# A change to a kernel

A Trainium2 kernel in raw Bass. Each change is traced through the code before it is run; then its result is given, and at the end why.

## The inputs

From the reference program:

~~~python
D_MODEL = 1024
BATCH = 1
SEQ = 1024
DEPTH = 1
DEC_BATCH = 1
DEC_SEQ = 256
PAST_LEN = 128
D_MIX = D_MODEL
HY_WIDTH = D_MIX // 2
HY_STREAMS = 3
SHORT_CONV = 3
FILT_BANDS = 16
FILT_EMB = 1 + 2 * FILT_BANDS
FILT_HIDDEN = 64
DECAY_TARGET = 1e-2
FAST_DECAY_PCT = 0.3
SLOW_DECAY_PCT = 1.5
N_HEADS = 8
QK_NOPE = 64
QK_ROPE = 32
QK_DIM = QK_NOPE + QK_ROPE
V_DIM = 64
MLA_WIDTH = N_HEADS * V_DIM
Q_LORA = 256
KV_LORA = 128
ROPE_THETA = 10000.0
Q_BLOCK = 128
D_FF = 4 * D_MODEL
PLE_DIM = 256
EPS = 1e-6
IN_COLS = HY_STREAMS * HY_WIDTH + Q_LORA + KV_LORA + QK_ROPE
kernel_name = "hymba_hyena_mla_encoder"
F32 = jnp.float32
~~~

The reference program's inputs, by name, type and shape:

~~~text
x_prompt: float32 [1, 1024, 1024]
x_sample: float32 [1, 256, 1024]
p_prompt: float32 [1, 1, 1024, 256]
p_sample: float32 [1, 1, 256, 256]
attn_norm_w: float32 [1, 1024]
w_in: float32 [1, 1024, 1952]
conv_w: float32 [1, 3, 1536]
conv_b: float32 [1, 1536]
filt_w1: float32 [1, 33, 64]
filt_b1: float32 [1, 64]
filt_freq: float32 [1, 64]
filt_w2: float32 [1, 64, 64]
filt_b2: float32 [1, 64]
filt_w3: float32 [1, 64, 1024]
filt_bias: float32 [1, 512]
q_a_norm_w: float32 [1, 256]
w_q_b: float32 [1, 256, 768]
kv_a_norm_w: float32 [1, 128]
w_kv_b: float32 [1, 128, 1024]
q_norm_w: float32 [1, 96]
k_norm_w: float32 [1, 96]
hy_out_norm_w: float32 [1, 512]
mla_out_norm_w: float32 [1, 512]
w_out: float32 [1, 1024, 1024]
mlp_norm_w: float32 [1, 1024]
w_mlp1: float32 [1, 1024, 4096]
w_mlp2: float32 [1, 4096, 1024]
w_ple_gate: float32 [1, 1024, 1024]
w_ple_proj: float32 [1, 256, 1024]
ple_norm_w: float32 [1, 1024]
~~~

## The kernel

This version passes the check below. Parts that the changes do not touch are left out, as marked.

~~~python
import math
from contextlib import ExitStack
import numpy as np
import concourse.bass as bass
from concourse import mybir
F32 = mybir.dt.float32
F32R = mybir.dt.float32r
ALU = mybir.AluOpType
ACT = mybir.ActivationFunctionType
AX = mybir.AxisListType
P = 128
D = 1024
LP, LS = 1024, 256
T = LP + LS
KD = D // P
HW = 512
CT = HW // P
NH, ROPE, QK = 8, 32, 96
EPS = 1e-6
BANK = 512
TOKENS = [(0, 512), (512, 512), (1024, 256)]
TZ = T + 1
SEG = [(0, 0, LP), (LP + 1, LP, LS)]
B_IN = 0
B_ATT = B_IN + 16
B_OUT = B_ATT + 7
B_MLP = B_OUT + 8
B_PLE = B_MLP + 64
B_GATE = B_PLE + 2
B_END = B_GATE + 8
J_IN = 0
# ... lines 32 to 35 left out
J_PLE = J_MLP + 96
J_GATE = J_PLE + 8
# ... lines 38 to 51 left out
        self.eng, self.sem, self.start, self.count = eng, sem, 0, 0
# ... lines 53 to 55 left out
    def settle(self, but=0):
# ... lines 57 to 61 left out
        self.before, self.per = self.start + self.count, per
# ... lines 63 to 66 left out
def build(nc, A, OUT):
    with ExitStack() as ctx:
        def sem(name):
            return ctx.enter_context(nc.semaphore(name))
# ... lines 71 to 73 left out
        def at(name, cols, offset, dt=F32, parts=P):
            assert offset % 32 == 0 and offset + 4 * cols <= SLAB - 32, (name, offset + 4 * cols)
            return nc.alloc_sbuf_tensor_at(name, [parts, cols], dt, offset=BASE + offset)
        TB, GB = 4 * T, 4 * BANK
        PRM, LSUM, NMAX, CON, RING = 0, 384, 704, 736, 1760
        R1 = RING + 6 * 4096
        R2 = R1 + 16 * TB
        ZB = -(-CT * 4 * TZ // 32) * 32
        R3 = R2 + 2 * ZB
        R4 = R3 + 4 * TB
# ... lines 84 to 92 left out
        ones, ident = con[:, 0:P], con[:, P:2 * P]
        wst = [at(f"wst{s}", 1024, RING + 4096 * s) for s in range(2)]
        wh = [at(f"wh{s}", 1024, RING + 4096 * (2 + s), F32R) for s in range(2)]
        wl = [at(f"wl{s}", 1024, RING + 4096 * (4 + s), F32R) for s in range(2)]
        def tok(t, k):
            return t[:, k * T:(k + 1) * T]
        def par(name, k=0):
            return prm[:, PCOL[name] + k:PCOL[name] + k + 1]
        SMALL = R4 + 8 * TB
# ... lines 102 to 104 left out
        kroot = at("kroot", 80, SMALL + 832)
        kinvt = at("kinvt", 80, SMALL + 1152)
# ... lines 107 to 133 left out
        tb = at("tb", 8 * BANK, R2 + ZB)
        tab = [yg[:, 0:1024], at("tab1", 1024, R2 + ZB + 16384)]
        kfr = [at("kfr0", 3 * BANK, R3 + 2048), at("kfr1", 3 * BANK, R3 + 10240)]
        quad = at("quad", 2 * BANK, R3 + 16384)
        ct = tb[:, 3 * BANK:8 * BANK]
        yt = at("yt", 4 * T, R3)
        om = zc
# ... lines 141 to 157 stand in the diff
        oc = at("oc", 256, R3 + 3 * TB + 3328, parts=64)
        krow = at("krow", P, R3, parts=80)
        kscale = [at("kscale0", T, R3), at("kscale1", T, R2), at("kscale2", T, R2 + 3 * TB)]
# ... lines 161 to 181 left out
        dsq, dss, drc, dt = [at(n, T, R3 + k * TB) for k, n in enumerate(["dsq", "dss", "drc", "dt"])]
        X = at("X", KD * T, R4)
# ... lines 184 to 192 left out
        def acc(j):
            s = j % 2 * 3 * BANK
            return ps[:, s:s + T]
        def bank(k, n=BANK):
            return ps[:, k * BANK:k * BANK + n]
        def sub(t, k):
            return t[:, k * P:(k + 1) * P]
# ... lines 200 to 206 stand in the diff
        w_hi, w_lo = sem("w_hi"), sem("w_lo")
        mm_done, acc_free = sem("mm_done"), sem("acc_free")
# ... lines 209 to 223 left out
        zf_mm, p_ready, inv_mm, inv_ev, hy_done = [sem(n) for n in ("zf_mm", "p_ready", "inv_mm", "inv_ev", "hy_done")]
        kv_sq, kv_var, kvf_ready, rows_out, kvb_in = [
            sem(n) for n in ("kv_sq", "kv_var", "kvf_ready", "rows_out", "kvb_in")]
        lat_n, lat_hi, lat_lo, lat_out, latr_out, lq_out = [
            sem(n) for n in ("lat_n", "lat_hi", "lat_lo", "lat_out", "latr_out", "lq_out")]
        lq_sq, lq_ev, epsq_ready, ys_out, y_in, gated = [
            sem(n) for n in ("lq_sq", "lq_ev", "epsq_ready", "ys_out", "y_in", "gated")]
        wk_in, wk_hi, wk_lo, wv_in, wv_hi, wv_lo, lk_in, latr_in = [
# ... lines 232 to 237 stand in the diff
        kscale_in = [sem(f"kscale_in{n}") for n in range(3)]
        pq_mm, c_sq, c_f, c_hi, c_lo = [sem(n) for n in ("pq_mm", "c_sq", "c_f", "c_hi", "c_lo")]
        qs_mm, qs_ev, rinv_ready, half_ready = [sem(n) for n in ("qs_mm", "qs_ev", "rinv_ready", "half_ready")]
        v_mm, v_hi, v_lo = sem("v_mm"), sem("v_hi"), sem("v_lo")
# ... lines 242 to 253 left out
        pp_sq, sig_used, y_done, y_out = sem("pp_sq"), sem("sig_used"), sem("y_done"), sem("y_out")
# ... lines 255 to 287 left out
        def _(sp):
# ... lines 289 to 380 left out
            sp.dma_start(A["lat"][0], x1c[:, 0:T]).then_inc(latr_out, 16)
# ... lines 382 to 384 left out
            sp.dma_start(x1c[:, 0:T], A["kvd"].broadcast_to([P, T])).then_inc(kvb_in, 16)
# ... lines 386 to 393 left out
            sp.wait_ge(acc_free, J_IN + 11)
            sp.dma_start(A["lat"][1], hraw[:, 0:T]).then_inc(lq_out, 16)
# ... lines 396 to 401 left out
            sp.wait_ge(acc_free, J_IN + 12)
            sp.dma_start(A["lat"][2], hraw[:, 0:T]).then_inc(lq_out, 16)
            load_att(B_ATT)
            sp.wait_ge(hy_done, 1)
# ... lines 406 to 413 stand in the diff
            def store_gated(c):
# ... lines 415 to 430 stand in the diff
            load_key_scale(0)
            load_key_scale(1)
            load_att(B_ATT + 1)
            store_gated(3)
            load_key_scale(2)
            load_att(B_ATT + 2)
# ... lines 437 to 452 left out
            sp.wait_ge(rows_ready, 3)
            sp.dma_start(A["hyd"].rearrange("a (t p) -> (a t) p", p=P), hyf[:, :]).then_inc(rows_out, 16)
            sp.wait_ge(n_lo, CT)
            for k in range(CT):
                sp.wait_ge(n_sq, k + 1)
                sp.dma_start(tok(X, k), tok(A["xT"], k)).then_inc(x_in[k], 16)
            sp.wait_ge(rows_out, 48)
            sp.wait_ge(c_f, 48)
            sp.dma_start(rhy[:, :], A["hyd"].broadcast_to([P, T])).then_inc(kscale_in[2], 16)
# ... lines 462 to 464 left out
            for k in range(CT, KD):
                sp.dma_start(tok(X, k), tok(A["xT"], k)).then_inc(x_in[k], 16)
            sp.wait_ge(rows_ready, 4)
# ... lines 468 to 477 left out
            for k in range(2):
                sp.dma_start(pst[k][:, :], tok(A["pT"], k)).then_inc(pst_in, 16)
            load_next(B_PLE, B_PLE % 2)
            load_next(B_PLE + 1, (B_PLE + 1) % 2)
# ... lines 482 to 491 stand in the diff
            def split(b, free=None, landed=None):
                act.wait_ge(w_loaded[b % 2], 16 * (b // 2 + 1) if landed is None else landed)
                if free is not None:
                    act.wait_ge(*free)
                fn(wh[b % 2][:, :], wst[b % 2][:, :], ACT.Copy).then_inc(w_hi, 1)
            def split_in(i, per, b, free):
                split(b, free, i * (8 * per) + 16 * (b // 2 + 1))
            def split_att(b, free=None):
                act.wait_ge(w_loaded[b % 2], 16 * (b // 2 + 1))
                if free is not None:
                    act.wait_ge(*free)
                fn(wh[b % 2][:, 0:BANK], wst[b % 2][:, 0:BANK], ACT.Copy).then_inc(w_hi, 1)
            def x_hi_part(k):
                act.wait_ge(x_in[k], 16)
                fn(tok(XH, k), tok(xraw, k), ACT.Identity, scale=par("attn_norm", k)).then_inc(x_hi, 1)
            def token_sums(t):
                act.wait_ge(xt_in[t % 5], 16 * (t // 5 + 1))
                fn(xt[t % 5][:, :], xt[t % 5][:, :], ACT.Square, accum_out=xsum[:, t:t + 1]).then_inc(x_sum, 1)
# ... lines 510 to 518 left out
            def middle_tap(i):
                act.wait_ge(acc_free, J_IN + i + 1)
                c, u = part(i)
                if u == 0 and c:
                    act.wait_ge(z_mul, c)
                if i > 12:
                    act.wait_ge(gated, i - 12)
                fn(conv_out(i), hraw[:, 1:1 + TZ], ACT.Identity, bias=tap(i, 3), scale=tap(i, 1)).then_inc(h_lin, 1)
# ... lines 527 to 597 left out
            fn(x1c[:, 0:T].bitcast(F32R), hraw[:, 0:T], ACT.Copy).then_inc(lat_hi, 1)
            split_at(12)
            def query_latent(k):
                act.wait_ge(mm_done, J_IN + 11 + k)
                if k == 0:
                    act.wait_ge(lat_out, 32)
                else:
                    fn(kvv[:, :], spare(J_IN + 11), ACT.Copy).then_inc(lq_ev, 1)
                fn(x1c[:, 0:T], acc(J_IN + 10 + k), ACT.Square).then_inc(lq_sq, 1)
                if k:
                    act.wait_ge(lq_out, 16)
                act.wait_ge(acc_free, J_IN + 10 + k)
                fn(hraw[:, 0:T], acc(J_IN + 10 + k), ACT.Identity, scale=par("q_a", k)).then_inc(acc_free, 1)
# ... lines 611 to 617 left out
                inverse_out(u)
            query_latent(1)
# ... lines 620 to 650 stand in the diff
                    act.wait_ge(o_ev, g)
                fn(oc[:, :], ps[64:128, 6 * BANK:6 * BANK + 256], ACT.Copy).then_inc(o_cp, 1)
            def query_square(j, i):
                o, n, _, _ = CHUNK[i]
# ... lines 655 to 660 stand in the diff
            def operand_hi(j, i, key):
                o, n, _, _ = CHUNK[i]
# ... lines 663 to 669 stand in the diff
                fn(dst[:, o:o + n], cfc[step % 2][:, 0:n], ACT.Copy).then_inc(c_hi, 1)
# ... lines 671 to 678 stand in the diff
                    act.wait_ge(pv_mm, 10 * (p - 1))
                fn(vs_[p % 2][:, :].rearrange("p (t h s c) -> p t h s c", t=10, h=2, s=2)[:, ta:tb, :, 0, :],
                   bank(value_bank(p, i), n).rearrange("p (t h c) -> p t h c", t=tb - ta, h=2), ACT.Copy).then_inc(v_hi, 1)
            def prepare(j, t):
                if 1 <= t <= 3:
                    operand_hi(j, t - 1, False)
# ... lines 685 to 688 left out
                if t >= 7 and j % 2 == 0:
                    value_hi(j // 2, t - 7)
            def exponentials(n):
# ... lines 692 to 694 left out
                if n >= 2:
                    act.wait_ge(t_mm, half_count(n - 1))
# ... lines 697 to 706 stand in the diff
                    act.wait_ge(pv_mm, 30)
                fn(hsq[k][:, :], hyr[k][:, :], ACT.Square).then_inc(n_sq, 1)
            def hyena_hi(k):
# ... lines 710 to 712 left out
                fn(hyh[k][:, :], hyr[k][:, :], ACT.Identity, scale=par("hy_norm", k)).then_inc(n_hi, 1)
            def output_square(k):
# ... lines 715 to 717 left out
                for c, o, n in SEG:
                    q = k * TZ + c
# ... lines 720 to 735 stand in the diff
            for n in range(80):
                h, t, g, u = n // 10, n % 10, n // 2, n % 2
                if g >= 2 and u == 0:
                    act.wait_ge(pv_mm, g - 1)
                for k, kt, kn in halves(n):
                    act.wait_ge(t_mm, k + 1)
                    fn(pth[g % 2][:, :].rearrange("p (k q) -> p k q", k=8)[:, kt:kt + kn, u * P:(u + 1) * P],
                       bank(4 + k % 2, kn * P).rearrange("p (k q) -> p k q", k=kn), ACT.Copy).then_inc(t_hi, 1)
# ... lines 744 to 757 left out
                if n == 75:
                    act.wait_ge(turned, 3)
                    fn(hyf[:, :], bank(7, P)[0:10, :], ACT.Copy).then_inc(rows_ready, 1)
# ... lines 761 to 824 left out
            for m in range(KD):
                if m % 2 == 1:
                    split(B7 + 6 + m // 2, (mm_done, J7 + 4 + m + 1))
                if m == 2:
                    act.wait_ge(pst_in, 32)
                    for k in range(2):
                        fn(xh[6 + k], pst[k][:, :], ACT.Copy).then_inc(h_hi, 1)
                if m < 6:
                    act.wait_ge(acc_free, J7 + 4 + m + 1)
                    x_part(m)
            for m in range(KD):
                act.wait_ge(mm_done, J_PLE + m + 1)
# ... lines 837 to 839 left out
                fn(dsq[:, :], acc(J_PLE + m), ACT.Square).then_inc(pp_sq, 1)
                act.wait_ge(acc_free, J_PLE + m)
                fn(pp[m], acc(J_PLE + m), ACT.Copy).then_inc(acc_free, 1)
# ... lines 843 to 846 left out
            for m in range(KD):
                j = J_GATE + m
                if m == 0:
                    side_root(1, D)
                act.wait_ge(mm_done, j + 1)
                act.wait_ge(acc_free, j)
                if m:
# ... lines 854 to 860 stand in the diff
        def _(pool):
            G = nc.gpsimd
# ... lines 863 to 867 left out
            def operand_lo(j, i, key):
# ... lines 869 to 871 left out
                hi, lo = (kh, kl) if key else (qh, ql)
                G.tensor_tensor(lo[j % 2][:, o:o + n], cfc[step % 2][:, 0:n], hi[j % 2][:, o:o + n].bitcast(F32),
                                ALU.subtract).then_inc(c_lo, 1)
            def query_scale(j):
                pool.wait_ge(qs_ev, j + 1)
# ... lines 877 to 898 left out
        def _(dve):
# ... lines 900 to 905 left out
            def split_att(b):
                dve.wait_ge(w_hi, b + 1)
                V.tensor_tensor(wl[b % 2][:, 0:BANK], wst[b % 2][:, 0:BANK], wh[b % 2][:, 0:BANK].bitcast(F32),
                                ALU.subtract).then_inc(w_lo, 1)
# ... lines 910 to 922 left out
            def scale(o, a, c):
# ... lines 924 to 959 left out
            def normed(i):
                dve.wait_ge(mm_done, J_IN + i + 1)
                if i:
                    dve.wait_ge(conv_done, conv_at(i))
                if i == 12:
                    dve.wait_ge(acc_free, J_IN + 12)
                for c, o, n in SEG:
                    tt(hraw[:, 1 + c:1 + c + n], acc(J_IN + i)[:, o:o + n], rx[:, o:o + n], ALU.mult)
                tell(acc_free)
# ... lines 969 to 1306 left out
            dve.wait_ge(mm_done, J_IN + 13)
# ... lines 1308 to 1317 left out
            V.tensor_tensor(wkl[:, :], wkr[:, :], wkh[:, :].bitcast(F32), ALU.subtract).then_inc(wk_lo, 1)
            def gate(c):
# ... lines 1320 to 1329 left out
                tell(gated)
            gate(0)
# ... lines 1332 to 1354 stand in the diff
            def query(j, i):
                o, n, _, _ = CHUNK[i]
                step = operand_step(j, i, False)
                dve.wait_ge(c_sq, 3 * j + i + 1)
                if step >= 2:
                    dve.wait_ge(c_lo, step - 1)
                V.tensor_tensor(cfc[step % 2][:, 0:n], bank(query_bank(j, i), n), tabq[:, o:o + n], ALU.mult
                                ).then_inc(c_f, 1)
            def query_sums(j):
                dve.wait_ge(qs_mm, j + 1)
                V.scalar_tensor_tensor(qms[:, j % 2 * 10:j % 2 * 10 + 10], bank(7, 10), 1.0 / QK, epsq[:, :],
                                       ALU.mult, ALU.add).then_inc(qs_ev, 1)
            def key(j, i):
                o, n, _, _ = CHUNK[i]
                p, e = j // 2, j % 2
                rows = slice(64 * e, 64 * e + 64)
                step = operand_step(j, i, True)
                dst = cfc[step % 2]
                scale_ = kscale[kscale_at(j)]
                if i == 0:
                    dve.wait_ge(kscale_in[kscale_at(j)], 16 * (j // 2 if j and j % 2 == 0 else j // 2 + 1))
                if step >= 2:
                    dve.wait_ge(c_lo, step - 1)
                V.tensor_tensor(dst[0:64, 0:n], om[rows, p * TZ + om_col(o):p * TZ + om_col(o) + n],
                                scale_[rows, o:o + n], ALU.mult)
                V.tensor_tensor(dst[64:128, 0:n], kroped[64:128, o:o + n], scale_[64:128, o:o + n],
                                ALU.mult).then_inc(c_f, 1)
            def value_lo(p, i):
                o, n, ta, tb = CHUNK[i]
                v5 = vs_[p % 2][:, :].rearrange("p (t h s c) -> p t h s c", t=10, h=2, s=2)
                dve.wait_ge(v_hi, 3 * p + i + 1)
                V.tensor_tensor(v5[:, ta:tb, :, 1, :], bank(value_bank(p, i), n).rearrange("p (t h c) -> p t h c", t=tb - ta, h=2),
                                v5[:, ta:tb, :, 0, :].bitcast(F32), ALU.subtract).then_inc(v_lo, 1)
# ... lines 1388 to 1396 left out
            def output(g):
# ... lines 1398 to 1400 left out
                V.tensor_tensor(om[64 * (h % 2):64 * (h % 2) + 64, c:c + 256],
                                bank(6, 256)[0:64, :], oc[:, :], ALU.add).then_inc(o_ev, 1)
# ... lines 1403 to 1415 left out
            def hyena_add(k):
# ... lines 1417 to 1419 left out
                V.tensor_tensor(hsq[0][:, :], hsq[0][:, :], hsq[k][:, :], ALU.add).then_inc(mix_add, 1)
            def hyena_lo(k):
# ... lines 1422 to 1439 stand in the diff
                h, t, g, u = n // 10, n % 10, n // 2, n % 2
                for k, kt, kn_ in halves(n):
                    dve.wait_ge(t_hi, k + 1)
                    q = (slice(None), slice(kt, kt + kn_), slice(u * P, (u + 1) * P))
                    V.tensor_tensor(ptl[g % 2][:, :].rearrange("p (k q) -> p k q", k=8)[q],
                                    bank(4 + k % 2, kn_ * P).rearrange("p (k q) -> p k q", k=kn_),
                                    pth[g % 2][:, :].rearrange("p (k q) -> p k q", k=8)[q].bitcast(F32),
                                    ALU.subtract).then_inc(t_lo, 1)
# ... lines 1448 to 1499 left out
            def hyena_residual(m):
                j = J_HY + m
                dve.wait_ge(mm_done, j + 1)
                if m == 0:
                    dve.wait_ge(kscale_in[2], 64)
                V.tensor_tensor(prod[m % 2][:, :], acc(j), rhy[:, :], ALU.mult).then_inc(acc_free, 1)
                dve.wait_ge(acc_free, j + 1)
                dve.wait_ge(x_in[m], 32)
                V.tensor_tensor(tok(X, m), tok(X, m), prod[m % 2][:, :], ALU.add).then_inc(res_ready, 1)
            def mla_residual(m):
                j = J_MLA + m
                dve.wait_ge(mm_done, j + 1)
                dve.wait_ge(res_ready, m + 1)
                V.tensor_tensor(tok(X, m), tok(X, m), acc(j), ALU.add).then_inc(acc_free, 1)
                dve.wait_ge(acc_free, j + 1)
# ... lines 1515 to 1521 left out
            V.tensor_scalar(ovar[:, :], ovar[:, :], 1.0 / HW, EPS, ALU.mult, ALU.add).then_inc(norm_var, 1)
            dve.wait_ge(norm_pow, 2)
            V.tensor_tensor(fac[:, :].rearrange("p (h t) -> p h t", h=NH), lsum[:, :].rearrange("p (h t) -> p h t", h=NH),
                            per_head(opow), ALU.mult).then_inc(o_fac, 1)
            hyena_residual(1)
            split(B_OUT + 2, B_OUT % 2)
            hyena_residual(2)
            hyena_residual(3)
# ... lines 1530 to 1543 stand in the diff
            split(B_OUT + 5, (B_OUT + 1) % 2)
            def x_part(k, scale=None):
                n = KD + k + 1 if scale is not None else 2 * KD + k + 1
                dve.wait_ge(n_hi, n)
                if scale is None:
                    V.tensor_tensor(xl[k], tok(X, k), xh[k].bitcast(F32), ALU.subtract).then_inc(n_lo, 1)
# ... lines 1550 to 1552 left out
            def add_square(m, ready):
                dve.wait_ge(*ready)
                if m % KD == 0:
                    V.tensor_copy(dss[:, :], dsq[:, :]).then_inc(n_sum, 1)
                else:
                    dve.wait_ge(n_sum, m)
                    V.tensor_tensor(dss[:, :], dss[:, :], dsq[:, :], ALU.add).then_inc(n_sum, 1)
# ... lines 1560 to 1622 left out
            for m in range(KD):
                if m:
# ... lines 1625 to 1634 stand in the diff
        def _(pe):
            mm = nc.tensor.matmul
            def passes(out, terms, first=True, last=True):
                n = len(terms)
                for k, ((ah, al), (bh, bl)) in enumerate(terms):
                    mm(out, ah, bh, start=first and k == 0, stop=False)
                    mm(out, ah, bl, start=False, stop=False)
                    ins = mm(out, al, bh, start=False, stop=last and k == n - 1)
                return ins
            def weights_ready(b):
                pe.wait_ge(w_lo, b + 1)
            def slot_ready(j):
                if not (isinstance(j, int) and j < 2):
                    pe.wait_ge(acc_free, j - 1)
            def linear(j, jslot, slot, subs, xs, waits=(), first=True, last=True, aside={}):
                if first:
                    slot_ready(j)
                for k, (s, (xh, xl)) in enumerate(zip(subs, xs)):
                    if waits:
                        pe.wait_ge(*waits[k])
                    for a, b in ((wh, xh), (wh, xl), (wl, xh)):
                        for o, n in TOKENS:
                            ins = mm(acc(jslot)[:, o:o + n], sub(a[slot], s), b[:, o:o + n],
                                     start=(first and k == 0 and a is wh and b is xh),
                                     stop=(last and k == len(subs) - 1 and a is wl))
                    if last and k == len(subs) - 1:
                        ins.then_inc(mm_done, 1)
                    for step in aside.get(k, ()):
                        step()
# ... lines 1664 to 1748 left out
            def kv_sums():
                pe.wait_ge(kv_sq, 1)
                for t in range(10):
                    mm(spare(J_IN + 9)[:, t:t + 1], sub(x1c, t), ones[:, 0:1], start=False, stop=False)
            def query_latent_sums(k):
                pe.wait_ge(lq_sq, k + 1)
                for t in range(10):
                    mm(spare(J_IN + 11 + k)[:, t:t + 1], sub(x1c, t), ones[:, 0:1], start=False, stop=False)
            def key_piece(q):
# ... lines 1758 to 1790 stand in the diff
                if i == 1:
                    pe.wait_ge(filt_lin, 2)
                linear(J_IN + i, J_IN + i, (B_IN + i) % 2, range(KD), xs, waits,
# ... lines 1794 to 1827 left out
            def first_units(k):
                if k == 1:
                    kv_turn()
                if k == 3:
                    pe.wait_ge(rows_ready, 1)
# ... lines 1833 to 1838 left out
            def last_units(k):
                if k == 0:
                    units(10)
# ... lines 1842 to 1860 stand in the diff
                if i == 0:
                    weights_ready(B_ATT + j // 2 * 2)
                    if j:
                        pe.wait_ge(c_f, 6 * j)
# ... lines 1865 to 1871 stand in the diff
                    s_ = 2 * e + k
                    for a, b in ((wh, LH), (wh, LL), (wl, LH)):
                        ins = mm(bank(query_bank(j, i), n), sub(a[w], s_), b[:, k * T + o:k * T + o + n],
                                 start=(k == 0 and a is wh and b is LH), stop=(k == 1 and a is wl))
                ins.then_inc(pq_mm, 1)
            def query_sums(j):
                if j:
# ... lines 1879 to 1885 stand in the diff
            def value(p, i):
                _, _, ta, tb = CHUNK[i]
                b = (B_ATT + 1) % 2
                vh, vl = (wvh, wvl) if p == 0 else (sub(wh[b], 0), sub(wl[b], 0))
                if i == 0:
                    if p:
                        weights_ready(B_ATT + 2 * p - 1)
                        pe.wait_ge(c_f, 12 * p + 3)
# ... lines 1894 to 1904 stand in the diff
                                   (vh[:, :], vl[:, :]))])
                ins.then_inc(v_mm, 1)
# ... lines 1907 to 1917 left out
            block(10, first_units)
            block(11, middle_units)
# ... lines 1920 to 1925 stand in the diff
                    query(j, t)
                elif t == 3:
                    query_sums(j)
                elif t >= 7 and j % 2 == 0:
                    value(j // 2, t - 7)
            def scores(n):
# ... lines 1932 to 1934 left out
                else:
                    pe.wait_ge(acc_free, J_ATT)
# ... lines 1937 to 1954 left out
            def values(g):
# ... lines 1956 to 1960 left out
                if g % 10 == 0:
                    pe.wait_ge(v_lo, 3 * p + 3)
# ... lines 1963 to 1969 left out
            def hyena_sums():
                pe.wait_ge(mix_add, 3)
                pe.wait_ge(qs_ev, 8)
# ... lines 1973 to 1975 left out
            def hyena_factor_turn():
                pe.wait_ge(norm_pow, 1)
                nc.tensor.transpose(bank(7, P)[0:10, :], hpow[:, :], ident).then_inc(turned, 1)
            def output_sums(k):
                pe.wait_ge(n_sq, CT + [1, 2, 4, 3][k])
                if k == 0:
# ... lines 1982 to 1993 stand in the diff
                turn(n)
# ... lines 1995 to 2037 left out
            x2 = list(zip(xh, xl))
# ... lines 2039 to 2063 left out
            for m in range(KD):
                if m % 4 == 0:
                    weights_ready(B_PLE + m // 4)
                linear(J_PLE + m, J_PLE + m, (B_PLE + m // 4) % 2, (2 * (m % 4), 2 * (m % 4) + 1),
                       x2[6:8], [(h_lo, 33), (h_lo, 34)])
            for m in range(2):
                weights_ready(B_GATE + m)
# ... lines 2071 to 2080 stand in the diff
    for g in range(GROUPS):
        n, R = (512, 4) if g in (1, 9) else (2048, 16)
# ... lines 2083 to 2119 left out
    return feat, np.ascontiguousarray(decay, dtype=np.float32)
def rotary_tables():
# ... lines 2122 to 2125 left out
    rot = np.concatenate([c, c, -s, s])
    q = np.float32(QK ** -0.5) * np.concatenate([np.ones((64, T), np.float32), rot])
# ... lines 2128 to 2138 stand in the diff
    return w.reshape(k // P, P, m // P, P).transpose(0, 2, 1, 3)
SWAP = list(range(16, 32)) + list(range(0, 16))
# ... lines 2141 to 2197 left out
def kernel(**inputs):
# ... lines 2199 to 2204 left out
    con, con2 = selections()
# ... lines 2206 to 2219 left out
    aps = {k: nc.dram_tensor(k, v.shape, F32, kind="ExternalInput").ap()
           for k, v in arrays.items()}
    for name in ("hz", "ys"):
        aps[name] = nc.dram_tensor(name, (CT, P, T), F32, kind="Internal").ap()
    aps["lat"] = nc.dram_tensor("lat", (3, P, T), F32, kind="Internal").ap()
    aps["lk"] = nc.dram_tensor("lk", (2, P, T), F32, kind="Internal").ap()
    aps["kvd"] = nc.dram_tensor("kvd", (1, T), F32, kind="Internal").ap()
    aps["kid"] = nc.dram_tensor("kid", (NH, T), F32, kind="Internal").ap()
    aps["hyd"] = nc.dram_tensor("hyd", (1, T), F32, kind="Internal").ap()
    aps["kf"] = nc.dram_tensor("kf", (GROUPS, P, 1024), F32, kind="Internal").ap()
# ... lines 2230 to 2234 left out
~~~

## The check

Each version is built for the chip and then run in the instruction-level simulator with its race detector on. The run must end, and the outputs must be finite and agree with the reference within bounds. A version can fail by a data race, a semaphore race, a deadlock, NaN or inf, wrong values, a read of memory that it has not written, or a refusal by the build. The simulator fills memory that was never written with NaN and refuses most reads of bytes that still belong to an earlier tile.

## Change 1, to the kernel above

~~~diff
--- before.py
+++ after.py
@@ -141,17 +141,17 @@
         LH = at("LH", 3 * T, R4, F32R)
         LL = at("LL", 3 * T, R4 + 3 * TB, F32R)
         lraw = at("lraw", 2 * T, R4 + 3 * TB)
-        ksq = [at(f"ksq{k}", T, R4 + [0, 1, 3, 4][k] * TB) for k in range(4)]
+        ksq = [at(f"ksq{k}", BANK, R2 + ZB + 15392 + 2048 * k) for k in range(2)]
         wkr = at("wkr", BANK, R4 + 6 * TB)
         wkl = at("wkl", BANK, R4 + 6 * TB, F32R)
         wkh = at("wkh", BANK, R4 + 6 * TB + 2048, F32R)
         latr = at("latr", T, R4 + 7 * TB)
-        krsq = latr
+        krsq = at("krsq", T, R4)
         ctab, kroped, tabq = [at(n, T, R3 + k * TB) for k, n in enumerate(["ctab", "kroped", "tabq"])]
         cshift = ctab
-        con2 = at("con2", 48, R3 + 3 * TB)
+        con2 = at("con2", 16, R3 + 3 * TB)
         selq = con2[:, 0:1]
-        selk = [con2[:, 8 * k:8 * k + 8] for k in range(1, 6)]
+        pairsel = con2[:, 8:10]
         wvr = at("wvr", P, R3 + 3 * TB + 2304)
         wvl = at("wvl", P, R3 + 3 * TB + 2304, F32R)
         wvh = at("wvh", P, R3 + 3 * TB + 2816, F32R)
@@ -200,7 +200,7 @@
         def spare(j):
             s = j % 2 * 3 * BANK + T
             return ps[:, s:s + 10]
-        kss = bank(6, 80)
+        kss = bank(6, 10)
         prm_in, filt_in, decay_in = sem("prm_in"), sem("filt_in"), sem("decay_in")
         w_in0, w_in1 = sem("w_in0"), sem("w_in1")
         w_loaded = [w_in0, w_in1]
@@ -232,6 +232,7 @@
             sem(n) for n in ("wk_in", "wk_hi", "wk_lo", "wv_in", "wv_hi", "wv_lo", "lk_in", "latr_in")]
         tabs_in, tabq_in = sem("tabs_in"), sem("tabq_in")
         kr_t, kr_u, kr_s, kr_sq = sem("kr_t"), sem("kr_u"), sem("kr_s"), sem("kr_sq")
+        kq_mm, kq_sq, kq_sum = sem("kq_mm"), sem("kq_sq"), sem("kq_sum")
         kp_mm, kp_ev, kss_mm, kss_ev, kinvt_ready, turned, rows_ready = [
             sem(n) for n in ("kp_mm", "kp_ev", "kss_mm", "kss_ev", "kinvt_ready", "turned", "rows_ready")]
         lq_in, lq_hi, lq_lo = sem("lq_in"), sem("lq_hi"), sem("lq_lo")
@@ -406,8 +407,8 @@
             sp.dma_start(wkr[:, :], A["wk"]).then_inc(wk_in, 16)
             sp.dma_start(tok(LH, 2).bitcast(F32), A["lk"][0]).then_inc(lk_in, 16)
             sp.dma_start(tok(LL, 2).bitcast(F32), A["lk"][1]).then_inc(lk_in, 16)
+            sp.dma_start(latr[:, :], A["lat"][0]).then_inc(latr_in, 16)
             sp.dma_start(A["ys"][0], tok(yt, 3)).then_inc(ys_out, 16)
-            sp.dma_start(latr[:, :], A["lat"][0]).then_inc(latr_in, 16)
             sp.wait_ge(ys_out, 16)
             sp.dma_start(con2[:, :], A["con2"]).then_inc(tabs_in, 16)
             sp.dma_start(wvr[:, :], A["wv"]).then_inc(wv_in, 16)
@@ -415,16 +416,15 @@
                 sp.wait_ge(gated, c + 1)
                 sp.dma_start(A["hz"][c], yg[:, :]).then_inc(hz_out, 16)
             store_gated(0)
+            sp.wait_ge(lq_out, 32)
+            for k in range(2):
+                sp.dma_start(tok(lraw, k), A["lat"][1 + k]).then_inc(lq_in, 16)
             sp.dma_start(ctab[:, :], A["tabk"]).then_inc(tabs_in, 16)
             store_gated(1)
             store_gated(2)
             sp.dma_start(tabq[:, :], A["tabq"]).then_inc(tabq_in, 16)
             sp.wait_ge(hz_out, 48)
             sp.dma_start(yg[:, :], A["ys"][0]).then_inc(y_in, 16)
-            sp.wait_ge(kss_mm, 1)
-            sp.wait_ge(lq_out, 32)
-            for k in range(2):
-                sp.dma_start(tok(lraw, k), A["lat"][1 + k]).then_inc(lq_in, 16)
             sp.wait_ge(rows_ready, 2)
             sp.dma_start(A["kid"].rearrange("h (t p) -> (h t) p", p=P), krow[:, :]).then_inc(rows_out, 16)
             sp.wait_ge(rows_out, 32)
@@ -482,10 +482,13 @@
             with sp.Fori(0, 4) as i:
                 load_next(i * 2 + B_GATE, B_GATE % 2)
                 load_next(i * 2 + (B_GATE + 1), (B_GATE + 1) % 2)
-            with sp.Fori(0, KD) as m:
+            with sp.Fori(0, 7) as m:
                 sp.wait_ge(y_done, m + 1)
                 sp.dma_start(OUT[:, bass.ds(m * T, T)], X[:, bass.ds(m * T, T)]).then_inc(y_out, 16)
-            sp.wait_ge(y_out, 16 * KD)
+            for c, (o, n) in enumerate(TOKENS):
+                sp.wait_ge(y_done, 8 + c)
+                sp.dma_start(OUT[:, 7 * T + o:7 * T + o + n], X[:, 7 * T + o:7 * T + o + n]).then_inc(y_out, 16)
+            sp.wait_ge(y_out, 16 * 10)
         @block.scalar
         def _(act):
             fn = nc.scalar.activation
@@ -620,31 +623,44 @@
             split_at(14)
             middle_tap(12)
             split_at(15)
+            def key_square(t):
+                act.wait_ge(kq_mm, t + 1)
+                if t >= 2:
+                    act.wait_ge(kq_sum, t - 1)
+                fn(ksq[t % 2][:, :], bank(3 + t % 2), ACT.Square).then_inc(kq_sq, 1)
             def key_part(q):
                 pair, i = q // 3, q % 3
                 o, n = TOKENS[i]
                 act.wait_ge(kp_mm, q + 1)
-                if q == 0:
-                    act.wait_ge(hy_done, 1)
-                fn(ksq[pair][:, o:o + n], bank(6 + q % 2, n), ACT.Square)
                 c = pair * TZ + om_col(o)
                 fn(om[:, c:c + n], bank(6 + q % 2, n), ACT.Identity, scale=par("k_norm")).then_inc(kp_ev, 1)
+            act.wait_ge(hy_done, 1)
             act.wait_ge(wk_in, 16)
             fn(wkh[:, :], wkr[:, :], ACT.Copy).then_inc(wk_hi, 1)
+            act.wait_ge(latr_in, 16)
+            fn(krsq[:, :], latr[:, :], ACT.Square).then_inc(kr_sq, 1)
             middle_tap(13)
-            for q in range(8):
-                key_part(q)
+            for t in range(10):
+                key_square(t)
             act.wait_ge(wv_in, 16)
             fn(wvh[:, :], wvr[:, :], ACT.Copy).then_inc(wv_hi, 1)
+            act.wait_ge(kq_sum, 11)
+            fn(kroot[:, :], kroot[:, :], ACT.Sqrt, bias=par("eps"), scale=1.0 / QK).then_inc(kss_ev, 1)
             act.wait_ge(kr_t, 1)
             fn(cshift[64:96, :], kroped[96:128, :], ACT.Copy).then_inc(kr_u, 1)
-            fn(krsq[:, :], latr[:, :], ACT.Square).then_inc(kr_sq, 1)
-            for q in range(8, 12):
+            for q in range(6):
                 key_part(q)
+            act.wait_ge(turned, 2)
+            fn(krow[:, :], bank(0, P)[0:80, :], ACT.Copy).then_inc(rows_ready, 1)
+            split_att(B_ATT, (mm_done, J_IN + 15))
+            middle_tap(14)
+            for k in range(2):
+                act.wait_ge(lq_in, 32)
+                fn(tok(LH, k), tok(lraw, k), ACT.Copy).then_inc(lq_hi, 1)
+                for q in range(6 + 3 * k, 9 + 3 * k):
+                    key_part(q)
             act.wait_ge(kr_s, 1)
             fn(kroped[96:128, :], kroped[64:96, :], ACT.Copy).then_inc(kr_u, 1)
-            middle_tap(14)
-            split_att(B_ATT, (mm_done, J_IN + 15))
             def output_lo(g):
                 act.wait_ge(pv_mm, g + 1)
                 if g:
@@ -655,6 +671,8 @@
                 act.wait_ge(pq_mm, 3 * j + i + 1)
                 if j and i == 0:
                     act.wait_ge(qs_mm, j)
+                if j == 0 and i == 0:
+                    act.wait_ge(gated, 3)
                 if j == 1 and i == 0:
                     act.wait_ge(c_f, 6)
                 fn((qsq1 if j else qsq0)[:, o:o + n], bank(query_bank(j, i), n), ACT.Square).then_inc(c_sq, 1)
@@ -663,7 +681,7 @@
                 step = operand_step(j, i, key)
                 act.wait_ge(c_f, step + 1)
                 if step == 0:
-                    act.wait_ge(mm_done, J_IN + 16)
+                    act.wait_ge(kp_mm, 12)
                 if j >= 2 and step == 6 * j:
                     act.wait_ge(s_mm, 10 * (j - 1))
                 dst = (kh if key else qh)[j % 2]
@@ -671,8 +689,6 @@
             def value_hi(p, i):
                 o, n, ta, tb = CHUNK[i]
                 act.wait_ge(v_mm, 3 * p + i + 1)
-                if p == 0 and i == 0:
-                    act.wait_ge(kss_mm, 1)
                 if p == 1 and i == 0:
                     act.wait_ge(gated, CT)
                 if p >= 2 and i == 0:
@@ -697,10 +713,6 @@
                 fn(ex[n % 2][:, 0:w], ps[:, n % 2 * 1024:n % 2 * 1024 + w], ACT.Exp,
                    bias=nmax[:, n % 2:n % 2 + 1], scale=rinv[:, h % 2 * 10 + t:h % 2 * 10 + t + 1],
                    accum_out=lsum[:, h * 10 + t:h * 10 + t + 1]).then_inc(s_exp, 1)
-            act.wait_ge(kss_mm, 1)
-            fn(kroot[:, :], kss, ACT.Sqrt, bias=par("eps"), scale=1.0 / QK).then_inc(kss_ev, 1)
-            act.wait_ge(turned, 2)
-            fn(krow[:, :], bank(7, P)[0:80, :], ACT.Copy).then_inc(rows_ready, 1)
             def hyena_square(k):
                 act.wait_ge(hz_in[k], 16)
                 if k == 0:
@@ -720,16 +732,16 @@
                     ins = fn(osq[k][:, o:o + n], om[:, q:q + n], ACT.Square)
                 ins.then_inc(n_sq, 1)
             for i in range(3):
-                value_hi(0, i)
-            act.wait_ge(lq_in, 32)
-            for k in range(2):
-                fn(tok(LH, k), tok(lraw, k), ACT.Copy).then_inc(lq_hi, 1)
-            for i in range(3):
                 query_square(0, i)
-            for i in range(3):
-                operand_hi(0, i, True)
-            for i in range(3):
-                operand_hi(0, i, False)
+            operand_hi(0, 0, True)
+            operand_hi(0, 1, True)
+            value_hi(0, 0)
+            operand_hi(0, 2, True)
+            operand_hi(0, 0, False)
+            value_hi(0, 1)
+            operand_hi(0, 1, False)
+            operand_hi(0, 2, False)
+            value_hi(0, 2)
             act.wait_ge(qs_mm, 1)
             middle_tap(15)
             exponentials(0)
@@ -854,7 +866,12 @@
                     act.wait_ge(sig_used, m)
                 else:
                     act.wait_ge(n_sum, 2 * KD)
-                fn(dsq[:, :], acc(j), ACT.Sigmoid).then_inc(acc_free, 1)
+                if m < 7:
+                    fn(dsq[:, :], acc(j), ACT.Sigmoid).then_inc(acc_free, 1)
+                else:
+                    for c, (o, n) in enumerate(TOKENS):
+                        act.wait_ge(mm_done, j + 1 + c)
+                        fn(dsq[:, o:o + n], acc(j)[:, o:o + n], ACT.Sigmoid).then_inc(acc_free, 1)
                 if m < 6:
                     split(B_GATE + 2 + m, (mm_done, j + 1))
         @block.gpsimd
@@ -1332,23 +1349,40 @@
             normed(13)
             lows(15)
             left_tap(13)
+            def key_total(t):
+                dve.wait_ge(kq_sq, t + 1)
+                V.tensor_reduce(kroot[:, :].rearrange("p (h t) -> p h t", h=NH)[:, :, t],
+                                ksq[t % 2][:, :].rearrange("p (h d) -> p h d", h=NH), AX.X, ALU.add).then_inc(kq_sum, 1)
+            key_total(0)
             right_tap(13)
+            for t in range(1, 5):
+                key_total(t)
             gate(1)
+            for t in range(5, 10):
+                key_total(t)
+            dve.wait_ge(kss_mm, 1)
+            dve.wait_ge(kq_sum, 10)
+            by_head = kroot[:, :].rearrange("p (h t) -> p h t", h=NH)
+            V.scalar_tensor_tensor(by_head, kss.unsqueeze(1).broadcast_to([P, NH, 10]), 0.25, by_head, ALU.mult, ALU.add
+                                   ).then_inc(kq_sum, 1)
             dve.wait_ge(latr_in, 16)
             dve.wait_ge(tabs_in, 32)
             V.scalar_tensor_tensor(kroped[:, :], latr[:, :], par("kr_norm"), ctab[:, :], ALU.mult, ALU.mult
                                    ).then_inc(kr_t, 1)
+            dve.wait_ge(kss_ev, 1)
+            V.reciprocal(kinvt[:, :], kroot[:, :]).then_inc(kinvt_ready, 1)
+            normed(14)
             dve.wait_ge(wv_hi, 1)
             V.tensor_tensor(wvl[:, :], wvr[:, :], wvh[:, :].bitcast(F32), ALU.subtract).then_inc(wv_lo, 1)
             dve.wait_ge(kr_u, 1)
             V.tensor_tensor(kroped[64:96, :], kroped[64:96, :], cshift[64:96, :], ALU.add).then_inc(kr_s, 1)
-            normed(14)
+            split_att(B_ATT)
             left_tap(14)
             right_tap(14)
             gate(2)
-            split_att(B_ATT)
-            dve.wait_ge(kss_ev, 1)
-            V.reciprocal(kinvt[:, :], kroot[:, :]).then_inc(kinvt_ready, 1)
+            for k in range(2):
+                dve.wait_ge(lq_hi, k + 1)
+                V.tensor_tensor(tok(LL, k), tok(lraw, k), tok(LH, k).bitcast(F32), ALU.subtract).then_inc(lq_lo, 1)
             dve.wait_ge(tabq_in, 16)
             scale(tabq[:, :], tabq[:, :], par("q_norm"))
             st.settle()
@@ -1422,18 +1456,17 @@
                 dve.wait_ge(n_hi, k + 1)
                 V.scalar_tensor_tensor(hyl[k], hyr[k][:, :], par("hy_norm", k), hyh[k][:, :].bitcast(F32),
                                        ALU.mult, ALU.subtract).then_inc(n_lo, 1)
-            for i in range(3):
-                value_lo(0, i)
-            for k in range(2):
-                dve.wait_ge(lq_hi, k + 1)
-                V.tensor_tensor(tok(LL, k), tok(lraw, k), tok(LH, k).bitcast(F32), ALU.subtract).then_inc(lq_lo, 1)
             key(0, 0)
             key(0, 1)
+            value_lo(0, 0)
+            key(0, 2)
+            query(0, 0)
+            value_lo(0, 1)
+            query(0, 1)
+            query(0, 2)
+            query_sums(0)
+            value_lo(0, 2)
             normed(15)
-            key(0, 2)
-            for i in range(3):
-                query(0, i)
-            query_sums(0)
             greatest(0)
             greatest(1)
             for n in range(80):
@@ -1530,14 +1563,14 @@
             split(B_OUT + 3, (B_OUT + 1) % 2)
             output_scale(0)
             output_scale(1)
+            hyena_residual(4)
             mixer_lo(0)
             output_scale(2)
             mixer_lo(1)
+            hyena_residual(5)
             output_scale(3)
             mixer_lo(2)
-            hyena_residual(4)
             mixer_lo(3)
-            hyena_residual(5)
             split(B_OUT + 4, B_OUT % 2)
             hyena_residual(6)
             hyena_residual(7)
@@ -1625,10 +1658,11 @@
                     dve.wait_ge(y_done, m)
                 st.link(V.scalar_tensor_tensor(dt[:, :], pp[m], par("ple_norm", m), dss[:, :],
                                                ALU.mult, ALU.mult))
-                dve.wait_ge(acc_free, J_GATE + m + 1)
-                V.tensor_tensor(dt[:, :], dt[:, :], dsq[:, :], ALU.mult).then_inc(sig_used, 1)
-                dve.wait_ge(sig_used, m + 1)
-                V.tensor_tensor(tok(X, m), tok(X, m), dt[:, :], ALU.add).then_inc(y_done, 1)
+                for c, (o, n) in enumerate(TOKENS if m == 7 else [(0, T)]):
+                    dve.wait_ge(acc_free, J_GATE + m + 1 + c)
+                    V.tensor_tensor(dt[:, o:o + n], dt[:, o:o + n], dsq[:, o:o + n], ALU.mult).then_inc(sig_used, 1)
+                    dve.wait_ge(sig_used, m + 1 + c)
+                    V.tensor_tensor(tok(X, m)[:, o:o + n], tok(X, m)[:, o:o + n], dt[:, o:o + n], ALU.add).then_inc(y_done, 1)
                 if m < 6:
                     split(B_GATE + 2 + m, (B_GATE + m) % 2)
         @block.tensor
@@ -1758,33 +1792,38 @@
                 pair, i = q // 3, q % 3
                 o, n = TOKENS[i]
                 if q == 0:
-                    pe.wait_ge(wk_lo, 1)
-                    pe.wait_ge(lk_in, 32)
-                    pe.wait_ge(inv_ev, 20)
+                    pe.wait_ge(kq_sum, 11)
                 if q >= 2:
                     pe.wait_ge(kp_ev, q - 1)
                 for a, b in ((wkh, LH), (wkh, LL), (wkl, LH)):
                     ins = mm(bank(6 + q % 2, n), sub(a, pair), b[:, 2 * T + o:2 * T + o + n],
                              start=(a is wkh and b is LH), stop=(a is wkl))
                 ins.then_inc(kp_mm, 1)
-            def key_sums(lo, hi):
-                if lo == 0:
-                    pe.wait_ge(kp_ev, 12)
-                    pe.wait_ge(kr_sq, 1)
-                    pe.wait_ge(tabs_in, 32)
-                for t in range(lo, hi):
-                    for k, sq in enumerate(ksq + [krsq]):
-                        ins = mm(kss.rearrange("p (h t) -> p h t", h=NH)[:, :, t], sub(sq, t), selk[k],
-                                 start=(k == 0), stop=(k == 4))
-                if hi == 10:
-                    ins.then_inc(kss_mm, 1)
+            def key_tokens(t):
+                if t == 0:
+                    pe.wait_ge(wk_lo, 1)
+                    pe.wait_ge(lk_in, 32)
+                    pe.wait_ge(acc_free, J_IN + 14)
+                if t >= 2:
+                    pe.wait_ge(kq_sq, t - 1)
+                o = 2 * T + t * P
+                for a, b in ((LH, wkh), (LL, wkh), (LH, wkl)):
+                    ins = mm(bank(3 + t % 2), a[:, o:o + P], b[:, :], start=(a is LH and b is wkh), stop=(b is wkl))
+                ins.then_inc(kq_mm, 1)
+            def rotary_sums():
+                pe.wait_ge(kr_sq, 1)
+                pe.wait_ge(inv_ev, 20)
+                for t in range(10):
+                    ins = mm(kss[:, t:t + 1], sub(krsq, t), ones[:, 0:1], start=True, stop=True)
+                ins.then_inc(kss_mm, 1)
             def kv_turn():
                 pe.wait_ge(kvf_ready, 1)
                 pe.wait_ge(zt_ev, 10)
                 nc.tensor.transpose(bank(6, P)[0:10, :], kvf[:, :], ident).then_inc(turned, 1)
             def key_scale_turn():
                 pe.wait_ge(kinvt_ready, 1)
-                nc.tensor.transpose(bank(7, P)[0:80, :], kinvt[:, :], ident).then_inc(turned, 1)
+                pe.wait_ge(acc_free, J_IN + 15)
+                nc.tensor.transpose(bank(0, P)[0:80, :], kinvt[:, :], ident).then_inc(turned, 1)
             xs = [(tok(XH, k), tok(XL, k)) for k in range(KD)]
             def block(i, aside, waits=()):
                 weights_ready(B_IN + i)
@@ -1842,19 +1881,25 @@
                 if k == 4:
                     query_latent_sums(1)
             def first_keys(k):
-                if 1 <= k < 7:
-                    key_piece(2 * k - 2)
-                    key_piece(2 * k - 1)
+                for t in {4: (0, 1, 2), 5: (3, 4), 6: (5, 6, 7), 7: (8, 9)}.get(k, ()):
+                    key_tokens(t)
+                if k == 5:
+                    rotary_sums()
             def last_keys(k):
-                if k < 3:
-                    key_sums(*[(0, 4), (4, 7), (7, 10)][k])
-                if k == 3:
+                if k < 4:
+                    for q in range(3 * k, 3 * k + 3):
+                        key_piece(q)
+                if k == 1:
                     key_scale_turn()
-                if 3 <= k < 6:
-                    value(0, k - 3)
-                if k == 6:
+                if k == 4:
                     for i in range(3):
                         query(0, i)
+                if k == 5:
+                    value(0, 0)
+                if k == 6:
+                    query_sums(0)
+                    value(0, 1)
+                    value(0, 2)
             def query(j, i):
                 o, n, _, _ = CHUNK[i]
                 w, e = B_ATT % 2, j % 2
@@ -1865,7 +1910,7 @@
                         pe.wait_ge(v_lo, 3 * ((j - 1) // 2 + 1))
                     else:
                         pe.wait_ge(lq_lo, 2)
-                        pe.wait_ge(acc_free, J_IN + 15)
+                        pe.wait_ge(rows_ready, 2)
                 elif j:
                     pe.wait_ge(c_f, 6 * j + i)
                 for k in range(2):
@@ -1879,7 +1924,7 @@
                     pe.wait_ge(c_f, 6 * j + 3)
                 else:
                     pe.wait_ge(c_sq, 3)
-                    pe.wait_ge(v_lo, 3)
+                    pe.wait_ge(kp_ev, 12)
                 for t in range(10):
                     ins = mm(bank(7)[:, t:t + 1], sub(qsq1 if j else qsq0, t), selq, start=True, stop=True)
                 ins.then_inc(qs_mm, 1)
@@ -1894,11 +1939,11 @@
                         pe.wait_ge(qs_ev, 2 * p + 1)
                     else:
                         pe.wait_ge(wv_lo, 1)
-                        pe.wait_ge(kss_ev, 1)
+                        pe.wait_ge(kp_ev, 12)
                 elif p or i == 2:
                     pe.wait_ge(v_lo, 3 * p + i if p else 1)
                 else:
-                    pe.wait_ge(rows_ready, 2)
+                    pe.wait_ge(qs_ev, 1)
                 for t in range(ta, tb):
                     ins = passes(bank(value_bank(p, i))[:, (t - ta) * P:(t - ta + 1) * P],
                                  [((LH[:, 2 * T + t * P:2 * T + (t + 1) * P], LL[:, 2 * T + t * P:2 * T + (t + 1) * P]),
@@ -1920,6 +1965,7 @@
             block(12, last_units)
             block(13, nothing)
             block(14, first_keys)
+            pe.wait_ge(kq_sq, 10)
             block(15, last_keys)
             def prepare(j, t):
                 if t < 3:
@@ -1982,12 +2028,11 @@
                     pe.wait_ge(rows_ready, 3)
                 for t in range(10):
                     ins = mm(bank(7, 80).rearrange("p (h t) -> p h t", h=NH)[:, 2 * k:2 * k + 2, t], sub(osq[k], t),
-                             selk[0][:, 0:2], start=True, stop=True)
+                             pairsel, start=True, stop=True)
                 ins.then_inc(norm_sum, 1)
             def output_factor_turn():
                 pe.wait_ge(o_fac, 1)
                 nc.tensor.transpose(bank(7, P)[0:80, :], fac[:, :], ident).then_inc(turned, 1)
-            query_sums(0)
             scores(0)
             scores(1)
             for n in range(80):
@@ -2071,10 +2116,20 @@
                 linear(J_GATE + m, J_GATE + m, (B_GATE + m) % 2, range(KD), x2,
                        [(n_lo, 2 * KD + 1 + k) for k in range(KD)] if m == 0 else (),
                        aside=asides(1, None, None, 0) if m else asides(1, 3, 6))
-            with pe.Fori(0, 3) as i:
+            with pe.Fori(0, 2) as i:
                 for u in range(2):
                     weights_ready(i * 2 + (B_GATE + 2 + u))
                     linear(i * 2 + (J_GATE + 2 + u), J_GATE + u, (B_GATE + u) % 2, range(KD), x2)
+            weights_ready(B_GATE + 6)
+            linear(J_GATE + 6, J_GATE + 6, B_GATE % 2, range(KD), x2)
+            weights_ready(B_GATE + 7)
+            slot_ready(J_GATE + 7)
+            slot = (B_GATE + 7) % 2
+            for o, n in TOKENS:
+                ins = passes(acc(J_GATE + 7)[:, o:o + n],
+                             [((sub(wh[slot], k), sub(wl[slot], k)), (x2[k][0][:, o:o + n], x2[k][1][:, o:o + n]))
+                              for k in range(KD)])
+                ins.then_inc(mm_done, 1)
 def fft_tables():
     out = np.zeros((GROUPS, P, 1024))
     b = np.arange(P)[:, None]
@@ -2128,11 +2183,9 @@
     return q.astype(np.float32), np.concatenate([rot, rot]).astype(np.float32)
 def selections():
     con = np.concatenate([np.ones((P, P)), np.eye(P)], 1)
-    s = np.zeros((P, 48))
+    s = np.zeros((P, 16))
     s[0:96, 0] = 1
-    for k in range(4):
-        s[0:64, 8 + 8 * k + 2 * k] = s[64:128, 8 + 8 * k + 2 * k + 1] = 1
-    s[0:32, 40:48] = 1
+    s[0:64, 8] = s[64:128, 9] = 1
     return con.astype(np.float32), s.astype(np.float32)
 def subtiles(w):
     k, m = w.shape
~~~

### Trace

1. Hunks in order.
- ksq becomes two BANK-wide buffers at R2+ZB+15392. krsq moves to R4. con2 shrinks to 16 columns and pairsel replaces selk.
- kss is now bank 6, 10 columns. New semaphores are kq_mm, kq_sq and kq_sum.
- SP: the latr load moves up and the lraw loads move before ctab. The output loop becomes 7 trips plus three chunks.
- ACT: key_square in banks 3/4, a new kroot place, krow from bank 0, the LH copies moved, and value_hi interleaved with operand_hi. The last sigmoid is in three chunks.
- DVE: key_total, the kss add, kinvt before normed(14), the LL subtracts earlier, value_lo interleaved with query, hyena_residual(4) and (5) moved, and the last gate chunked.
- PE: key_tokens, rotary_sums, key_scale_turn into bank 0, new asides for blocks 14 and 15, query_sums(0) moved into block 15, and new waits in query, query_sums and value. The last gate is chunked.
- Host: the selections array has 16 columns.

2. Is con2 consistent? The host array is (P,16), the tile has 16 columns, selq is column 0 and pairsel is columns 8:10. Row sets 0:64 and 64:128 match selk[0][:, 0:2] of before. No reader of selk remains in the printed lines.

3. Is krsq at R4 safe under LH? ACT writes it after `act.wait_ge(hy_done, 1)` and latr_in. PE reads it in rotary_sums after kr_sq 1, then increments kss_mm. DVE waits kss_mm 1 before raising kq_sum to 11. ACT waits kq_sum 11 before its later `fn(tok(LH, k), ...)`. That chain closes it.

4. ksq rotation. key_square(0) and (1) are free; key_square(2) waits kq_sum 1, and key_square(9) waits 8. key_total(t) waits kq_sq t+1. For PE, key_tokens(2) waits kq_sq 1, so bank 3 has been read, and key_tokens(9) waits 8. Token 0 waits acc_free J_IN+14, so block 13 has left banks 3 to 5. Block 15 reuses them after `pe.wait_ge(kq_sq, 10)`. Bytes: 15392+4096 = 19488, inside ZB = 20512. If that is om's fourth chunk (the zc line is left out), it is rewritten by key_part 9 to 11, which ACT issues after kq_sum 11.

5. kroot: ten totals make kq_sum 10, and the kss add waits 10 and makes 11. ACT takes the root after 11, and DVE inverts after kss_ev 1. The 0.25 factor is the only trace of the layout of the rotary square; latr was summed over 32 rows before, and now over all 128 with 0.25. This is right if the 32 rows stand four times. kroped uses latr at rows 64:96 and 96:128, which suggests copies, but the weight layout is left out.

6. Bank 6: kss is read by DVE before kq_sum 11, and key_piece(0) waits kq_sum 11. Bank 0: key_scale_turn waits acc_free J_IN+15, hence normed(14) has read acc(14). query(0,0) then waits rows_ready 2, after ACT has read bank 0.

7. krow shares R3 with ctab and cshift. ACT now writes krow, partitions 0 to 79, columns 0 to 127, after `act.wait_ge(turned, 2)`. DVE reads `cshift[64:96, :]` in the kr_s add. Partitions 64 to 79 overlap. What does turned 2 imply? It follows kinvt_ready and acc_free J_IN+15, both raised on DVE before the kr_s add in program order. ACT waits kr_s only after key_part 11. The key pieces before krow depend on kq_sum and kp_ev, also earlier. No printed line orders the read before the write. This is a real candidate for a data race, though the DVE add probably runs well before PE reaches the transpose.

8. DVE startup around kr_t: it waits latr_in and tabs_in 32. ctab is now behind `sp.wait_ge(lq_out, 32)`, which SP satisfies from stores already issued after acc_free J_IN+12. No cycle there. wv_hi and kr_u precede their waits on ACT too.

9. Block 15 in PE order: k=4 issues query(0,0..2), k=5 value(0,0), and k=6 query_sums(0), value(0,1), value(0,2).
- query(0,0) waits lq_lo 2, raised by DVE after gate(2), and rows_ready 2; both can arrive.
- value(0,0) waits wv_lo 1 and kp_ev 12.
- query_sums(0) waits c_sq 3 and kp_ev 12. ACT runs query_square(0,0..2) first, so c_sq reaches 3 and qs_mm reaches 1.
- value(0,1): i is 1 and p is 0, so neither `if i == 0` nor `elif p or i == 2` is taken. The else branch is `pe.wait_ge(qs_ev, 1)`.

10. Who raises qs_ev to 1? Only DVE query_sums(0), by `.then_inc(qs_ev, 1)`. The new DVE order is key(0,0), key(0,1), value_lo(0,0), key(0,2), query(0,0), value_lo(0,1), query(0,1), query(0,2), query_sums(0).
- value_lo(0,0) waits v_hi 1: ACT gives it after operand_hi(0,1,True), and v_mm 1 exists. It passes.
- query(0,0) waits c_sq 1 and, at its step, c_lo. It passes.
- value_lo(0,1) waits `v_hi, 3 * p + i + 1` = 2.

11. Does v_hi reach 2? ACT value_hi(0,1) waits `v_mm, 3 * p + i + 1` = 2. v_mm 2 comes from PE value(0,1), which stands at qs_ev 1. qs_ev 1 needs DVE query_sums(0), which stands behind value_lo(0,1) in the DVE stream. The cycle is DVE (v_hi 2), ACT (v_mm 2), PE (qs_ev 1), DVE. In the old code value(0,1) waited rows_ready 2, so this edge is new. No other engine increments these semaphores, and timing cannot break the cycle.

12. Remaining places. The last gate: mm_done J_GATE+8, +9, +10 match `j + 1 + c`; acc_free and sig_used are counted the same way; y_done 8, 9, 10 match SP, and y_out is 7+3 = 10 transfers. The PE chunks of 512, 512 and 256 fall on separate banks, so the sigmoid on one bank does not touch the next. hyena_residual(4) and (5) move earlier on DVE; their products wait only for PE.

13. Weighing: the cycle of steps 9 to 11 is certain on every schedule and stops the run before any output. The krow overlap of step 7 is met earlier in the stream, but its report depends on how the detector treats accesses that time separates. The 0.25 factor is a lesser doubt. The forecast is a deadlock, with the data race second.

Verdict before the run: it deadlocks (chance of passing: 3 in 100).

### Result

The version failed with a data race.

~~~text
RaceCondition: Single-core race (core 0)
WRITE(krow_124) without proper synchronization with prior op READ(ctab_116) which is DVE instruction #373, but this WRITE is only synchronized with DVE instructions through #371.
Prior Instruction I-3064 : DVE TensorTensor wait:S[kr_u]>=1 out=[dt.float32@kroped_117_set+81920:[[1280, 32], [1, 1280]]] in=[dt.float32@kroped_117_set+81920:[[1280, 32], [1, 1280]], dt.float32@ctab_116_set+81920:[[1280, 32], [1, 1280]]] op=AluOpType.add  update:S[kr_s]++1
Current Instruction I-838 : ACT Activation wait:S[turned]>=2 out=[dt.float32@krow_124_set:[[128, 80], [1, 128]]] in=[dt.float32@ps_set:[[4096, 80], [1, 128]], 0, 1, 0] func=ActivationFunctionType.Copy  update:S[rows_ready]++1
~~~

## Trying a fix

Step 7 already names this fault. The message's WRITE, I-838, is ACT's krow copy at turned>=2. The prior READ, I-3064, is DVE #373, the kr_s add on ctab_116, and DVE is covered only through #371. A repair can put kr_s 1 before krow. Moving the wait with its kroped copy also orders key(0, 0), which otherwise reads kroped without kr_u 2. The cycle in steps 9 to 11 needs DVE query_sums(0) before value_lo(0, 1).

~~~diff
--- before.py
+++ after.py
@@ -651,4 +651,6 @@
             for q in range(6):
                 key_part(q)
+            act.wait_ge(kr_s, 1)
+            fn(kroped[96:128, :], kroped[64:96, :], ACT.Copy).then_inc(kr_u, 1)
             act.wait_ge(turned, 2)
             fn(krow[:, :], bank(0, P)[0:80, :], ACT.Copy).then_inc(rows_ready, 1)
@@ -660,6 +662,4 @@
                 for q in range(6 + 3 * k, 9 + 3 * k):
                     key_part(q)
-            act.wait_ge(kr_s, 1)
-            fn(kroped[96:128, :], kroped[64:96, :], ACT.Copy).then_inc(kr_u, 1)
             def output_lo(g):
                 act.wait_ge(pv_mm, g + 1)
@@ -1462,8 +1462,8 @@
             key(0, 2)
             query(0, 0)
+            query_sums(0)
             value_lo(0, 1)
             query(0, 1)
             query(0, 2)
-            query_sums(0)
             value_lo(0, 2)
             normed(15)
~~~

kr_s 1 covers both ctab reads, and rows_ready 2 then carries the kroped copy through the kid store and key-scale load to key(0, 0). DVE reaches kr_s without needing krow, so no cycle arises. query_sums(0) needs only qs_mm 1, which PE gives before value(0, 1), so qs_ev 1 arrives. Totals are unchanged. The main risk is another overlap behind the first stop, in buffers whose places are left out. Chance of passing: 72 in 100.

The patched version passed the check.

The run confirms that the patched version passes. It was not run on a chip. The patch cures the `ctab` overlap by ordering it, but no run separated its hunks, so the `key(0, 0)` race and the `qs_ev` cycle rest on the code alone. `krow` now also waits for the `kroped` copy, and `value_lo(0, 1)` gives up its place directly after `query(0, 0)`. The change's other moves stay.

## Why change 1 failed

A write into aliased bytes must be ordered after the last read of the old alias; where another engine made that read, this takes a semaphore path from it, direct or through other engines. A signal raised earlier on the reader's queue does not supply it. Before the change, ACT's `act.wait_ge(kr_s, 1)` stood ahead of the `krow` write in its own stream.

The chip is exposed too: the Trainium skill's architecture page calls unsynchronised access between independent engines a real hazard. An early write would corrupt the rotary keys; whether timing ever produces it was not run.

The trace in hindsight. Step 7 found the exact pair, then discounted it: "the DVE add probably runs well before PE reaches the transpose". Step 13 ranked it second on a doubt about "accesses that time separates". Elapsed time supplies no order; the check names a race detector, and step 7's own finding that nothing orders the read was enough. `krow` follows block 15's k == 1 transpose, while the cycle needs k == 6, so the race was met first.

The cycle of steps 9 to 11 stands in the printed code, but the failing run stopped before it. The patched version lacks it: DVE `query_sums(0)` now precedes `value_lo(0, 1)`, so `qs_ev` can reach 1.

No step visited `key(0, 0)` reading `kroped[64:128]`. The change moved the last `kroped` copy behind `krow` and `rows_ready`, and no printed DVE wait covers it; a second race is likely, not run. In the patched version the copy precedes `rows_ready` 2, on which the key-scale path depends. The body of `load_key_scale` is left out, so that it raises the `kscale_in` count that `key(0, 0)` waits for is taken from its name and its call after the `kid` store.

To carry over. When an aliased buffer's writer is moved ahead of a wait on the same engine, check that its remaining waits cover the last read of the old alias; signals raised earlier on the reader's queue do not. An unordered pair early in the run outranks a later certain deadlock.
